# A change to a kernel

A Trainium2 kernel in raw Bass. Each change is traced through the code before it is run; then its result is given, and at the end why.

## The inputs

From the reference program:

~~~python
D_MODEL = 1024
BATCH = 1
SEQ = 256
DEPTH = 2
EPS = 1e-6
D_FF = -(-8 * D_MODEL // (3 * 256)) * 256
POOL_WINDOWS = (2, 4, 8, 16)
POOL_WIDTH = D_MODEL // 2
POOL_GROUP = POOL_WIDTH // len(POOL_WINDOWS)
HGRN_HEADS = 4
HGRN_DK = 128
HGRN_DV = (D_MODEL // 2) // HGRN_HEADS
HGRN_CHUNK = 64
HGRN_KW = HGRN_HEADS * HGRN_DK
HGRN_VW = HGRN_HEADS * HGRN_DV
HYB_IN = POOL_WIDTH + 2 * HGRN_KW + 2 * HGRN_VW
HYB_OUT = POOL_WIDTH + HGRN_VW
DIL_GROUPS = ((128, 1), (512, 4), (2048, 16))
ATT_HEADS_PER_GROUP = 8
ATT_HEAD_DIM = 64
ATT_GROUP_WIDTH = ATT_HEADS_PER_GROUP * ATT_HEAD_DIM
N_ATT_HEADS = len(DIL_GROUPS) * ATT_HEADS_PER_GROUP
ATT_QKV = 3 * len(DIL_GROUPS) * ATT_GROUP_WIDTH
ATT_OUT = ATT_GROUP_WIDTH
REL_BUCKETS = 32
REL_MAX_DIST = 2048
N_HYB = (DEPTH + 1) // 2
N_ATT = DEPTH // 2
D_MIX = D_MODEL
FOX_HEADS = 8
FOX_HEAD_DIM = 64
FOX_WIDTH = FOX_HEADS * FOX_HEAD_DIM
Q_BLOCK = 128
S5_WIDTH = D_MIX - FOX_WIDTH
S5_GROUP = 16
S5_STATE = 64
def setup_inputs(seed=0):
    out = dict(first_inputs(seed))
    for name, value in second_inputs(seed + 1).items():
        if name != "x":
            out[name + "_2"] = value
    return out
def setup_inputs(seed=0):
    import zlib
    import numpy as np
    out = dict(_drawn_inputs(seed))
    spreads = {}
    factors = {'s5_a_re_2': 64.0,
     's5_a_im_2': 33.464,
     's5_log_dt_2': 41.136,
     's5_b_re_2': 40.496,
     's5_b_im_2': 38.424,
     's5_c_re_2': 51.176,
     's5_c_im_2': 43.112,
     's5_b_glu_2': 52.529,
     'mlstm_conv_b_2': 27.375,
     'mlstm_i_bias_2': 36.987,
     'moe_b_group_2': 22.079,
     'moe_b_expert_2': 26.955}
    for name, (base, spread) in spreads.items():
        noise = np.random.default_rng([zlib.crc32(name.encode()), seed]).standard_normal(out[name].shape)
        drawn = base * np.exp(spread * noise) if base else spread * noise
        out[name] = jnp.asarray(drawn.astype(out[name].dtype))
    for name, factor in factors.items():
        out[name] = (out[name] * factor).astype(out[name].dtype)
    return out
~~~

## The kernel

This version passes the check below. Parts that the changes do not touch are left out, as marked.

~~~python
import math
from contextlib import ExitStack
import numpy as np
import concourse.bass as bass
from concourse import mybir
ALU = mybir.AluOpType
ACTF = mybir.ActivationFunctionType
F32 = mybir.dt.float32
F32R = mybir.dt.float32r
I32 = mybir.dt.int32
AX = mybir.AxisListType
P = 128
S = 256
D = 1024
# ... lines 15 to 22 left out
ARENA = 16128
# ... lines 24 to 27 left out
TWO_PI = 2.0 * math.pi
# ... lines 29 to 39 left out
    out, at = {}, 0
# ... lines 41 to 48 left out
def weight_plan():
# ... lines 50 to 55 left out
        for at, count in ranges:
# ... lines 57 to 67 left out
    def rows(name, count):
# ... lines 69 to 114 left out
PLAN, FIRST = weight_plan()
# ... lines 116 to 135 left out
    at = 1
# ... lines 137 to 153 left out
        at = last + (4 if p < 5 else 5)
# ... lines 155 to 162 left out
    piece.update((x, 22) for x in ADA_BEHIND_LEVELS)
    place, count, before, load = [], [], [], {}
# ... lines 165 to 191 left out
    place, count, before = [], [], []
    last, times, near, far = {}, {}, 0, 0
    for n, (_, kind, _, _, _) in enumerate(PLAN):
# ... lines 195 to 206 left out
RAW_PLACE, RAW_COUNT, RAW_BEFORE = raw_plan()
class Sig:
    def __init__(self, sem):
        self.sem, self.n = sem, 0
class Own:
# ... lines 212 to 219 left out
    def frees(self, ins, u):
        sem, n = u.free
        ins.then_inc(sem, 1)
        self.last = (sem, n)
        return self.last
    def wait(self, at=None):
        sem, n = at or self.last
        self.e.wait_ge(sem, n)
class Use:
    def __init__(self, b, fill, free, before, piece):
        self.b, self.fill, self.free, self.before, self.piece = b, fill, free, before, piece
class Ring:
    def __init__(self, base, fill, free):
        self.base, self.fill, self.free = base, fill, free
        size = len(fill)
        self.i, self.filled, self.freed, self.prior, self.uses = 0, [0] * size, [0] * size, [None] * size, {}
    def take(self, tag, piece, k=1, fill=None, free=None):
        size = len(self.fill)
        b = (self.i + (-self.i) % k) % size
        self.i = (b + k) % size
        before = []
        for j in range(b, b + k):
            if self.prior[j] and self.prior[j] not in before:
                before.append(self.prior[j])
        last = b + k - 1
        if fill is None:
            self.filled[last] += 1
            fill = (self.fill[last], self.filled[last])
        if free is None:
            self.freed[last] += 1
            free = (self.free[last], self.freed[last])
        u = Use(self.base + b, fill, free, before, piece)
        for j in range(b, b + k):
            self.prior[j] = free
        assert tag not in self.uses, tag
        self.uses[tag] = u
        return u
def v3(ap, n):
    return ap.rearrange("p (a b) -> p a b", a=n)
def v4(ap, n, m):
    return ap.rearrange("p (a b c) -> p a b c", a=n, b=m)
def rep(ap, n):
    return ap.unsqueeze(1).to_broadcast([ap.shape[0], n, ap.shape[1]])
def wide(ap, n):
    return ap.unsqueeze(2).to_broadcast([ap.shape[0], ap.shape[1], n])
class Region:
    def __init__(self, t, at, end):
        self.t, self.at, self.end = t, at, end
    def take(self, n):
        at = self.at
        self.at += n
        assert self.at <= self.end, (self.at, self.end)
        return self.t[:, at:at + n]
def build(nc, a, out):
    ctx = ExitStack()
    with ctx:
# ... lines 276 to 287 left out
        XT = sb("XT", 2048)
        XHL = sb("XHL", 4096, F32R)
        GHF = plain("GHF", 2048)
        GH = sb("GH", 2048, F32R)
        GLF = plain("GLF", 2048)
        GL = sb("GL", 2048, F32R)
        ACC = sb("ACC", 1024)
        AD = sb("AD", 2048)
        T1R = rounded("T1R", 2048)
        T1 = sb("T1", 2048)
        T2R = rounded("T2R", 2048)
        T2 = sb("T2", 2048)
        RS = sb("RS", 1024)
# ... lines 301 to 304 left out
        AR = sb("AR", ARENA)
# ... lines 306 to 321 left out
        s_gh, s_gl = sig("s_gh_made"), sig("s_gl_made")
        ring = Ring(0, [sig(f"s_bank{i}_filled").sem for i in range(4)], [sig(f"s_bank{i}_free").sem for i in range(4)])
# ... lines 324 to 327 left out
        def par(name, a0=0, n=None, p=P):
            at, w = PO[name]
            n = w - a0 if n is None else n
            return PR[0:p, at + a0:at + a0 + n]
        def cst(name, a0=0, n=None, p=P):
            at, w = CO[name]
            n = w - a0 if n is None else n
            return CT[0:p, at + a0:at + a0 + n]
        ident, onesd = cst("ident"), cst("onesd")
        xhl = v4(XHL[:, :], 2, 8)
        xh, xl = xhl[:, 0], xhl[:, 1]
        gh, gl = v3(GH[:, :], 8), v3(GL[:, :], 8)
# ... lines 340 to 345 left out
        def bank(b, lo=0, hi=512, p=P, p0=0):
            t = PSA if b < 4 else PSB
            o = (b % 4) * 512
            return t[p0:p0 + p, o + lo:o + hi]
# ... lines 350 to 370 left out
        GLB, at = {}, 0
# ... lines 372 to 395 left out
        tmps = {j: [v3(AR[:, x + 512 * i:x + 512 * i + 512], 2) for i in range(2)] for j, x in tmp_at.items()}
        aux2 = AR[:, 6144:6144 + AN - 1024]
        r = Region(AR, 0, ARENA)
        btab = r.take(6144)
        aqf, akf = v3(r.take(3072), 12), v3(r.take(3072), 12)
        avt = v3(r.take(3072), 2)
        apts = [T2[:, 768:1536], r.take(768)]
        aSb = [T1[:, 0:768], T1[:, 768:1536], T2[:, 0:768]]
        aot = GHF[:, 1024:2048]
        r = Region(AR, 0, ARENA)
        YS, fqf, fuf = (v3(r.take(1024), 4) for _ in range(3))
        glu = [v3(AR[:, r.at + 1024 * x:r.at + 1024 * x + 1024], 2) for x in range(2)]
        fkf, fvt = v3(r.take(1024), 4), v3(r.take(1024), 2)
# ... lines 409 to 423 stand in the diff
        mvt, mog = v3(r.take(2048), 2), v3(r.take(2048), 8)
        mpad, macc = [r.take(260) for _ in range(4)], [r.take(256) for _ in range(4)]
        mlf, mg, mmr, mwk = (r.take(256)[0:8, :] for _ in range(4))
        mSb, mDb = [r.take(256) for _ in range(3)], [r.take(256) for _ in range(2)]
        mpts = [r.take(256) for _ in range(2)]
        mnm, mem = SM[:, 500:532], SM[:, 532:564]
        mden, mrd = SM[:, 564:580], SM[:, 580:596]
        r = Region(ARR, 0, ARENA)
        eouts = [(r.take(1024), r.take(1024)) for _ in range(3)] + [
            (t[:, 0:1024], t[:, 1024:2048]) for t in (T2R,)]
        eperm_at = r.at
        eperm = [r.take(256) for _ in range(NJOB)]
# ... lines 436 to 472 left out
        s_s5a, s_s5d, s_s5b, s_s5p = sig("s_s5_act"), sig("s_s5_dve"), sig("s_s5_blk"), sig("s_s5_pool")
        s_trig, s_ang, s_grot, s_ys = (sig(f"s_{n}_made") for n in ("trig", "ang", "grot", "ys"))
# ... lines 475 to 481 left out
        s_s5r = sig("s_s5_read")
        s_ot, s_rx, s_glum, s_em = (sig(f"s_{n}_made") for n in ("ot", "route", "glum", "em"))
# ... lines 484 to 495 left out
        def _(e):
            taken = [0]
            def mm(o, l, r, start, stop, skip=False):
                return e.matmul(o, l, r, start=start, stop=stop, skip_group_check=skip)
# ... lines 500 to 503 left out
            def use(tag, k=1, of=ring, fill=None, free=None):
                u = of.take(tag, taken[0] - 1, k, fill, free)
                for sem, n in u.before:
                    e.wait_ge(sem, n)
                return u
# ... lines 509 to 622 left out
            def into_features(stage, src, by, ready, each=1):
                st = STAGE[stage]
                for j in range(8):
# ... lines 626 to 630 left out
                    for m in range(2):
                        to, part = bank(u.b, o + m * P, o + m * P + P), src[:, m * 1024 + j * P:m * 1024 + j * P + P]
# ... lines 633 to 635 left out
            def into_features_by_tiles(st, by, ready, between):
                us = [use(("tp", st, j), free=(s_t2.sem, 8 * st + j + 2)) for j in range(0, 8, 2)]
                for m in range(2):
                    e.wait_ge(*ready[m])
                    for j in range(8):
                        o, at = j % 2 * 256 + m * P, m * 1024 + j * P
                        to, part = bank(us[j // 2].b, o, o + P), XT[:, at:at + P]
                        t = e.transpose(to, part, ident) if by is None else mm(to, part, by[:, m, :], True, True)
                        if m and j % 2:
                            t.then_inc(us[j // 2].fill[0], 1)
# ... lines 646 to 706 left out
            def turn_out(stage, src, tiles):
                us = [use((stage, "tf", f), free=(s_gl.sem, GLB[stage] + f // 2 + 1)) for f in range(0, 4, 2)]
# ... lines 709 to 872 left out
            def turn_heads(g):
                if g:
                    e.wait_ge(s_gl.sem, GLB["att"] + 1)
# ... lines 876 to 884 left out
            def early_rows(m, x):
                if not early:
                    early.extend(piece() for _ in range(2))
                    e.wait_ge(s_gl.sem, GLB["att"] + 1)
# ... lines 889 to 913 left out
            early_rows(1, 0)
# ... lines 915 to 929 stand in the diff
            e.wait_ge(s_foxg.sem, 16)
            for k in range(8):
                e.wait_ge(s_t2.sem, 8 * STAGE["fox"] + k + 1)
                t = mm(bank(u.b, 0, 256, p=8), foxg[:, k, :], t2[:, k, :], k == 0, k == 7)
            t.then_inc(u.fill[0], 1)
            def s5_in(i):
# ... lines 936 to 953 stand in the diff
                e.wait_ge(*pring.uses["pt", 16 + i].free)
                for kt in range(qt + 1):
                    t = mm(bank(4 + qt, h * 64, h * 64 + 64), fpts[i % 2][:, kt * P:(kt + 1) * P],
# ... lines 957 to 972 stand in the diff
                h, qt = divmod(i, 2)
# ... lines 974 to 977 left out
                mm(bank(u.b, n - P, n), ident, cst("causal"), True, False, skip=True)
                t = mm(bank(u.b, 0, n), fq_at[h % 2][:, h // 2, qt * P:qt * P + P], fk_at[h % 2][:, h // 2, 0:n],
                       False, True, skip=True)
# ... lines 981 to 988 stand in the diff
                    if (i - 2) % 8 == 0:
# ... lines 990 to 993 left out
                if i == 0:
                    features(("fq", 1), "fox")
                if i == 2:
# ... lines 997 to 1004 stand in the diff
            def gate_units(us, ks):
                for s, u in enumerate(us):
                    for f in range(2):
                        for k in ks:
                            ff = 2 * s + f
                            t = mm(bank(u.b, f * 256, f * 256 + 256), glu[k // 2][:, k % 2, ff * P:ff * P + P],
                                   YS[:, k, :], k == f == 0, k == 3, skip=True)
                    if 3 in ks:
                        t.then_inc(u.fill[0], 1)
            for s in range(2):
                down(s, GLB["fox"] + 1, s == 0, False)
# ... lines 1016 to 1027 stand in the diff
                busy(2)
                u = use((("moe", l), "ranks"))
# ... lines 1030 to 1053 left out
            def moe(l):
# ... lines 1055 to 1072 left out
                def turn_product(i):
                    u = use((stage, "turned", i), free=(s_gl.sem, GLB[stage] + i + 1))
# ... lines 1075 to 1078 left out
                def expert_down(i):
# ... lines 1080 to 1084 left out
                    for kk in range(2):
                        n, h, lo = piece()
                        e.wait_ge(s_gl.sem, GLB[stage] + i + 1)
# ... lines 1088 to 1172 left out
            def mls_value(i):
                h, qt = divmod(i, 2)
                bb = 4 + (h // 2) % 2
# ... lines 1176 to 1218 left out
        def _(e):
            A = Own(e, s_act)
            high, known = [0], [0]
            def act(o, i, f, bias=0.0, scale=1.0, accum=None):
                if accum is None:
                    return e.activation(o, i, f, bias=bias, scale=scale)
                return e.activation(o, i, f, bias=bias, scale=scale, accum_out=accum)
# ... lines 1226 to 1234 left out
            def filled(u):
                if u.piece >= 0:
                    hi_to(u.piece + LOOK)
                e.wait_ge(*u.fill)
# ... lines 1239 to 1293 left out
            def keep_turned(i, n, dst, val):
# ... lines 1295 to 1299 left out
                e.copy(dst[:, 0:n * P], PSB[:, o:o + n * P]).then_inc(u.free[0], 1)
# ... lines 1301 to 1349 left out
            def gate(stage, i):
                u, tmp = ring.uses[stage, "g", i], tmps[STAGE[stage]][i % 2]
                filled(u)
                if i >= 2:
                    e.wait_ge(s_gl.sem, GLB[stage] + i - 1)
# ... lines 1355 to 1410 left out
            s_dt, s_mag, s_th, s_nn, s_cs, s_sn = s5c[0:6]
            half = cst("half", 0, 1)
            for i in range(NF):
                gate(("ffn", 1), i)
                if i == 0:
                    A(act(s_dt, par("ldt"), ACTF.Exp), s_s5a)
                if i == 3:
                    e.wait_ge(s_s5d.sem, 1)
                    A(act(s_mag, s_mag, ACTF.Exp), s_s5a)
                    e.wait_ge(s_s5d.sem, 2)
                    act(s_sn, s_th, ACTF.Sin)
# ... lines 1422 to 1434 stand in the diff
                    A.wait()
                    act(sS[i - 7], sS[i - 7], ACTF.Sin)
                    A(act(sC[i - 7], sC[i - 7], ACTF.Sin, scale=-1.0, bias=half), s_trig)
                high_of(("ffn", 1), i)
            post(3, ("ffn", 1))
            for x in (GHF, GLF):
                A(act(v3(x[:, :], 16), ident.unsqueeze(1).to_broadcast([P, 16, P]), ACTF.Copy, scale=0.0))
            A.wait()
            for j in range(8):
                keep_features(STAGE["fox"], j, 1.0, 0.0)
# ... lines 1445 to 1448 left out
                A(act(x, x, ACTF.Ln, bias=1.0), s_lsa)
            def s5_in(i):
# ... lines 1451 to 1460 stand in the diff
                    A(e.copy(dst[x][o:o + 8, :, :], src(x)), s_rows)
            A.wait()
            head_rows(fq_at, lambda x: ident[0:8, x:8:2].unsqueeze(2).to_broadcast([8, 4, 256]))
            filled(ring.uses["fgate"])
            log_sigmoid(0, fcw)
            def keep_projected(name, half, dst):
                u = ring.uses[name, half]
                filled(u)
                if name in ("fq", "fk"):
                    for x in range(2):
                        here = slice(64 * x, 64 * x + 64)
                        t = act(dst[x][here, 2 * half:2 * half + 2, :], v3(bank(u.b, p=64, p0=64 * x), 2), ACTF.Copy,
                                scale=0.125 if name == "fq" else 1.0)
                        if x:
                            A.frees(t, u)
# ... lines 1476 to 1491 stand in the diff
                    h, qt = divmod(i, 2)
                    n, c = P * (qt + 1), 8 * qt + h
                    u = ring.uses["fs", i]
                    filled(u)
                    sbf = fSb[i % 3][:, 0:n]
                    e.wait_ge(s_neg.sem, 16 + i + 1)
# ... lines 1498 to 1505 stand in the diff
                    keep_projected("fq", 1, fq_at)
                if i == 2:
                    keep_projected("fk", 1, fk_at)
                if i == 5:
                    keep_projected("fv", 1, fvt)
# ... lines 1511 to 1521 stand in the diff
                act(fqf[:, 2 * s, :], bank(u.b, 0, 256), ACTF.Sigmoid, bias=par("bglu", 2 * s, 1))
# ... lines 1523 to 1529 stand in the diff
                def gathered(tile):
                    u = ring.uses[stage, "in", tile]
                    filled(u)
                    for half in range(2):
                        A(e.copy(xh[:, 4 * half:4 * half + 4, tile * P:tile * P + P], v3(bank(u.b + half), 4)), s_xhj)
                def placed(tile):
                    u = ring.uses[stage, "places", tile]
                    filled(u)
                    A(e.copy(eperm[tile * (NJOB - 1)], bank(u.b, 0, 256)))
                    A.frees(e.copy(etab[tile], bank(u.b, 256, 264)), u)
# ... lines 1540 to 1679 left out
        def _(e):
# ... lines 1681 to 1683 left out
            def ts(o, i, s1, s2, op0, op1=None):
                if op1 is None:
                    return e.tensor_scalar(o, i, s1, None, op0)
                return e.tensor_scalar(o, i, s1, s2, op0, op1)
            def stt(o, i, s, j, op0, op1):
                return e.scalar_tensor_tensor(out=o, in0=i, scalar=s, in1=j, op0=op0, op1=op1)
            def tt(o, i, j, op):
                return e.tensor_tensor(o, i, j, op)
            def red(o, i, op):
                return e.tensor_reduce(o, i, AX.X, op)
            def scan(o, x, y, op0, op1):
                return e.tensor_tensor_scan(o, x, y, 0.0, op0, op1)
            def lo_to(n):
                while low[0] <= min(n, KNOWN[known[0]]):
                    m = low[0]
                    low[0] += 1
                    e.wait_ge(s_hi.sem, m + 1)
                    V(tt(lo_slot(m), raw_slot(m), hi_slot(m).bitcast(F32), ALU.subtract), s_lo)
                    for x in ADA_STEP.get(m, ()):
                        ada_step(x)
                    if m in ADA_END:
                        ada_end(ADA_END[m])
                    for g in meanwhile:
                        next(g, None)
            def filled(u):
                if u.piece >= 0:
                    lo_to(u.piece + LOOK)
                e.wait_ge(*u.fill)
# ... lines 1712 to 1848 left out
            def layer_norm_by_tiles(k):
# ... lines 1850 to 1854 left out
                def centred(m, gain):
                    tile, by = slice(m * 1024, m * 1024 + 1024), nmu[:, m:m + 1]
# ... lines 1857 to 1894 left out
            def low_of(made, a_, b_, src):
                e.wait_ge(s_gh.sem, made)
                V(tt(gl[:, a_:b_, :], src, gh[:, a_:b_, :].bitcast(F32), ALU.subtract), s_gl)
# ... lines 1898 to 1967 left out
            for li, h in enumerate(levels):
                us = [(pring if li % 2 else ring).uses["lev", li, half] for half in range(2)]
# ... lines 1970 to 1987 left out
                for half, u in enumerate(us):
                    dst = Am[:, 4 * half:4 * half + 4, :]
# ... lines 1990 to 2084 left out
            for i in range(16):
# ... lines 2086 to 2104 left out
                if i == 14:
                    lo_to(ends[2] - 1)
            normalize_heads(1)
# ... lines 2108 to 2113 stand in the diff
                c3 = TWO_PI - c1 - c2
                V.wait()
                V(ts(n, x, 1.0 / TWO_PI, ROUND, ALU.mult, ALU.add))
                V.wait()
                V(ts(n, n, ROUND, None, ALU.subtract))
                for c in (c1, c2, c3):
                    V.wait()
                    V(stt(x, n, -c, x, ALU.mult, ALU.add))
                V.wait()
                V(ts(x, x, 3.1415925, -3.1415925, ALU.min, ALU.max), s_s5d)
            def angles():
                c1 = 6.28125
                c2 = 0.0019350051879882812
                c3 = TWO_PI - c1 - c2
                n = An_n
                for i in range(4):
# ... lines 2130 to 2166 stand in the diff
                V(e.reciprocal(dn, dn))
                V(tt(zre, lre, are, ALU.mult))
                V(tt(x0, lim, aim, ALU.mult))
                V(tt(zim, lim, are, ALU.mult))
                V(tt(x1, lre, aim, ALU.mult))
                V.wait()
                V(tt(zre, zre, x0, ALU.add))
                V(tt(zim, zim, x1, ALU.subtract))
                V.wait()
                V(tt(zre, zre, dn, ALU.mult))
# ... lines 2177 to 2216 stand in the diff
                low_of_product(("ffn", 1), i)
                if i == 1:
# ... lines 2219 to 2221 left out
            for _ in setup:
                pass
            post(3, ("ffn", 1))
            def log_sigmoid(k, x, w, ahead=-1):
                V.wait()
                V(stt(w, x, -1.0, x, ALU.mult, ALU.min), s_lsd)
                lo_to(ahead)
# ... lines 2229 to 2232 left out
            V.frees(ts(fcf, bank(u.b, 0, 256, p=8), par("fb", 0, 1, p=8), None, ALU.add), u)
# ... lines 2234 to 2237 left out
            V(scan(fcw, fcf, fcw, ALU.add, ALU.add))
            V.wait()
            V(ts(fcf, fcw, -1.0, None, ALU.mult), s_cpos)
            def s5_skip(i):
                u = ring.uses["s5y", i]
# ... lines 2243 to 2278 stand in the diff
                    yield
            states = s5_states()
            for n in range(FIRST["fox"] + 2, FIRST["fox"] + 8):
                lo_to(n + LOOK)
                next(states)
            for i in range(16):
                h, qt = divmod(i, 2)
                n, c = P * (qt + 1), 8 * qt + h
                u = ring.uses["fs", i]
                filled(u)
# ... lines 2289 to 2312 stand in the diff
                re = rl[:, :, 4:20].rearrange("p m (g e) -> p m g e", g=4)
                def onehot(o, x, top, sig=None):
                    V.wait()
                    V(tt(o, x, wide(top, 4), ALU.is_equal))
# ... lines 2317 to 2321 left out
                    V(tt(o, o, wide(r_m1, 4), ALU.is_equal), sig)
# ... lines 2323 to 2352 left out
                V(ts(r_tile, cst("tt", 0, NJOB), r_a, None, ALU.is_gt))
# ... lines 2354 to 2397 left out
                    V(ts(epick[tile][:, m * P:m * P + P], cst("tt", 0, P), r_q[:, m:m + 1], -float(P * tile),
                         ALU.subtract, ALU.is_equal), s_pick)
# ... lines 2400 to 2418 left out
            def moe(l):
                stage = ("moe", l)
                route(l)
                for i in range(NTURN + 1):
                    j, x = divmod(i, 4)
                    if i:
                        u = ring.uses[stage, "turned", i - 1]
                        filled(u)
                        e.wait_ge(s_gh.sem, GLB[stage] + i)
# ... lines 2428 to 2494 left out
            for i in range(16):
# ... lines 2496 to 2523 left out
                if i == 14:
                    low_of(GLB["mls"] + 1, 0, 4, mog[:, 0:4, :])
            for x in (4, 6):
                lo_to(ends[STAGE["mls"]] - 10 + x)
                heads_out(x)
                low_of(GLB["mls"] + x // 2, x, x + 2, mog[:, x:x + 2, :])
            layer_norm_by_tiles(2)
            moe(1)
            layer_norm_by_tiles(3)
        @block.gpsimd
# ... lines 2534 to 2540 stand in the diff
                name, kind, at, c, half = PLAN[n]
                if RAW_BEFORE[n] is not None:
                    e.wait_ge(s_lo.sem, RAW_BEFORE[n] + 1)
                dst, landed = raw_slot(n), s_raw[RAW_PLACE[n]]
# ... lines 2545 to 2556 left out
                elif kind == "n":
                    e.dma_start(dst, m.rearrange("o p n -> (o p) n")[half * P:half * P + P, :]).then_inc(landed.sem, 16)
                elif kind == "c":
                    e.dma_start(v3(dst, 8), m[:, c:c + P].rearrange("(k p) n -> p k n", p=P)).then_inc(landed.sem, 16)
# ... lines 2561 to 2563 left out
                else:
                    e.dma_start(dst, m[c:c + P, 0:1024]).then_inc(landed.sem, 16)
# ... lines 2566 to 2572 left out
            def load_ada(x):
# ... lines 2574 to 2581 left out
                elif i == 29:
                    e.wait_ge(s_gh.sem, 1)
# ... lines 2584 to 2587 left out
            def row(dst, r, at, landed):
                n = dst.shape[1]
                e.dma_start(dst, a["rows"][r:r + 1, at:at + n].to_broadcast([P, n])).then_inc(landed.sem, 16)
            def gate_rows(n):
                e.wait_ge(s_xl.sem, 8 * (n + 1))
                row(RS[:, :], n, 0, s_gate)
                for half in range(2):
                    row(post_row[half], 4 + n, 512 * half, s_gate)
            def norm_rows(k):
# ... lines 2597 to 2603 stand in the diff
            rows_at.update({FIRST["moe", 0] - NRAW: (norm_rows, 0), FIRST["moe", 0] + 20: (norm_rows, 1),
                            FIRST["mls"] + 20: (norm_rows, 2), FIRST["moe", 1] + 20: (norm_rows, 3)})
# ... lines 2606 to 2661 left out
        at, n = CO[name]
# ... lines 2663 to 2694 left out
def kernel(**inputs):
# ... lines 2696 to 2706 left out
        at, n = PO[name]
# ... lines 2708 to 2733 left out
    ct, ax = shape_constants()
    at = AO["relb"][0]
    ax[0:32, at:at + 24] = f["rel_bias"]
    nc = bacc.Bacc("TRN2", target_bir_lowering=False, num_devices=1)
    rows = np.concatenate([f["ada_b"].reshape(4, 3, D)[:, 2], f["norm_post"].reshape(4, D),
# ... lines 2739 to 2754 left out
~~~

## The check

Each version is built for the chip and then run in the instruction-level simulator with its race detector on. The run must end, and the outputs must be finite and agree with the reference within bounds. A version can fail by a data race, a semaphore race, a deadlock, NaN or inf, wrong values, a read of memory that it has not written, or a refusal by the build. The simulator fills memory that was never written with NaN and refuses most reads of bytes that still belong to an earlier tile.

## Change 1, to the kernel above

~~~diff
--- before.py
+++ after.py
@@ -409,15 +409,25 @@
         fcf, fcw = r.take(256)[0:8, :], r.take(256)[0:8, :]
         fot = AR[:, r.at + 256:r.at + 1280]
         fSb, fpts = [r.take(256) for _ in range(3)], [r.take(256) for _ in range(2)]
-        sC, sS = ([v3(r.take(1024), 4) for _ in range(4)] for _ in range(2))
-        s5c = [r.take(16) for _ in range(13)]
+        fpr = v3(AR[:, r.at:r.at + 1024], 4)
+        sC, sS = ([v3(r.take(512), 4) for _ in range(4)] for _ in range(2))
+        BT2, CT2 = ([v3(r.take(512), 4) for _ in range(2)] for _ in range(2))
+        blk2 = r.take(1024)
+        DBt = v3(r.take(128), 4)
+        s5c = [r.take(16) for _ in range(16)]
+        r = Region(AR, 15312, ARENA)
         foxg, mlsg = v3(r.take(64), 8), r.take(128)
-        blk = AR[:, 1024:2048]
-        An_n = fkf
+        blk, cblk = AR[:, 1024:2048], AR[:, 2048:3072]
+        An_n = v3(AR[:, 3072:3584], 4)
         BT = [v3(AD[:, 512 * x:512 * x + 512], 4) for x in range(2)]
         CTt = [v3(AD[:, 1024 + 512 * x:1536 + 512 * x], 4) for x in range(2)]
-        Br, Bi, sGr, sGi = (v3(x, 4) for x in (T1[:, 0:1024], T1[:, 1024:2048], T2[:, 0:1024], T2[:, 1024:2048]))
-        sHr, Nn = v3(RS[:, :], 4), v3(ACC[:, :], 4)
+        s5v = [v4(T1[:, 1024 * x:1024 * x + 1024], 2, 4) for x in range(2)]
+        sGr, sGi = v3(T2[:, 0:512], 4), v3(T2[:, 512:1024], 4)
+        sHr, Nn = v3(RS[:, 0:512], 4), v3(ACC[:, 0:512], 4)
+        def by_parity(ap):
+            return ap.rearrange("p a (k e) -> p a e k", e=2)
+        def parity(ap):
+            return ap.rearrange("p a (e k) -> p a e k", e=2)
         fq_at, fk_at = (tuple(v3(x[:, 1024 * y:1024 * y + 1024], 4) for y in range(2)) for x in (GHF, GLF))
         r = Region(AR, 0, ARENA)
         mqk = [v3(r.take(2048), 8) for _ in range(2)]
@@ -915,15 +925,24 @@
             down_by_tiles(range(2, 4), [GLB["att"] + 2] * 2, True, att_sums, between=lambda: early_rows(1, 1))
             pre(3)
             def s5_blocks(at):
-                for k, (where, src) in enumerate(((15, lambda r, i: blk[:, r * 512 + i * P:r * 512 + i * P + P]),
-                                                  (27, lambda r, i: v4(blk, 2, 4)[:, r, i, :]))):
+                for k, (where, src) in enumerate(((9, cblk), (18, blk), (21, blk2))):
                     if at == where:
                         e.wait_ge(s_s5b.sem, 1 + k)
                         for r in range(2):
                             u = use(("s5t", k, r))
                             for i in range(4):
-                                t = e.transpose(bank(u.b, i * P, i * P + P), src(r, i), ident)
+                                t = e.transpose(bank(u.b, i * P, i * P + P), v4(src, 2, 4)[:, r, i, :], ident)
                             t.then_inc(u.fill[0], 1)
+                if at == 24:
+                    u = use("s5db")
+                    e.wait_ge(*ring.uses["s5t", 0, 1].free)
+                    for i in range(4):
+                        for r in range(2):
+                            for jj in range(4):
+                                c = r * 512 + i * P + 32 * jj
+                                t = mm(bank(u.b, 32 * i, 32 * i + 32, p=32, p0=32 * jj), blk[:, c:c + 32],
+                                       CTt[r][:, i, 32 * jj:32 * jj + 32], r == 0, r == 1, skip=True)
+                    t.then_inc(u.fill[0], 1)
             gated(("ffn", 1), NF, s5_blocks)
             into_features_by_tiles(STAGE["fox"], None, [(s_xn.sem, 14), (s_xn.sem, 16)], 9)
             u = use("fgate")
@@ -936,18 +955,28 @@
                 for pair in range(2):
                     us = [use(("s5b", i, 2 * pair + x)) for x in range(2)]
                     for r in range(2):
-                        for x, u in enumerate(us):
-                            rows = slice(64 * pair + 32 * x, 64 * pair + 32 * x + 32)
-                            t = mm(bank(u.b, r * 256, r * 256 + 256), BT[r][rows, i, :], fuf[rows, i, :], True, True)
-                            if r:
-                                t.then_inc(u.fill[0], 1)
+                        for odd, by in enumerate((BT2[r], BT[r])):
+                            for x, u in enumerate(us):
+                                rows = slice(64 * pair + 32 * x, 64 * pair + 32 * x + 32)
+                                t = mm(bank(u.b, r * P, r * P + P), by[rows, i, :], fuf[rows, i, odd * P:odd * P + P],
+                                       odd == 0, odd == 1, skip=True)
+                                if r and odd:
+                                    t.then_inc(u.fill[0], 1)
             def s5_out(i):
                 u = use(("s5y", i))
                 e.wait_ge(s_grot.sem, i + 1)
-                for x, (r, src) in enumerate(((0, sHr), (0, Nn), (1, sC[i]), (1, sS[i]))):
+                states = ((0, sHr), (0, Nn), (1, sC[i]), (1, sS[i]))
+                for x, (r, src) in enumerate(states):
                     for jj in range(4):
-                        t = mm(bank(u.b, 0, 256, p=32, p0=32 * jj), CTt[r][:, i, 32 * jj:32 * jj + 32], src[:, jj, :],
-                               x == 0, x == 3, skip=True)
+                        mm(bank(u.b, P, 2 * P, p=32, p0=32 * jj), CTt[r][:, i, 32 * jj:32 * jj + 32], src[:, jj, :],
+                           x == 0, x == 3, skip=True)
+                for jj in range(4):
+                    mm(bank(u.b, 0, P, p=32, p0=32 * jj), DBt[32 * jj:32 * jj + 32, i, :],
+                       fuf[32 * jj:32 * jj + 32, i, 0:P], True, False, skip=True)
+                for x, (r, src) in enumerate(states):
+                    for jj in range(4):
+                        t = mm(bank(u.b, 1, P, p=32, p0=32 * jj), CT2[r][:, i, 32 * jj:32 * jj + 32],
+                               src[:, jj, 0:P - 1], False, x == 3, skip=True)
                 t.then_inc(u.fill[0], 1)
             def fox_value(i):
                 h, qt = divmod(i, 2)
@@ -957,16 +986,19 @@
                            fvt[:, kt, h * 64:h * 64 + 64], kt == 0, kt == qt)
                 t.then_inc(s_val.sem, 1)
             features(("fu", 0), "fox")
-            for k in range(2):
+            for k in range(3):
                 e.wait_ge(*ring.uses["s5t", k, 1].free)
             e.wait_ge(*ring.uses["fu", 0].free)
             s5_in(0)
             features(("fu", 1), "fox")
+            s5_in(1)
             features(("fq", 0), "fox")
+            e.wait_ge(*ring.uses["fu", 1].free)
             features(("fk", 0), "fox")
-            s5_in(1)
+            s5_in(2)
             tokens(("fv", 0))
-            e.wait_ge(*ring.uses["fu", 1].free)
+            e.wait_ge(s_s5d.sem, 4)
+            e.wait_ge(*ring.uses["s5db"].free)
             wait_sums_read(STAGE["fox"])
             e.wait_ge(s_rows.sem, 4)
             def fox_scores(i):
@@ -981,8 +1013,8 @@
                 t.then_inc(u.fill[0], 1)
             fox_scores(0)
             for i in range(18):
-                if i in (4, 11):
-                    s5_in(2 + i // 7)
+                if i == 3:
+                    s5_in(3)
                 if i < 15:
                     fox_scores(i + 1)
                 if i >= 2:
@@ -997,8 +1029,8 @@
                     features(("fk", 1), "fox")
                 if i == 5:
                     tokens(("fv", 1))
-                if i in (3, 9, 15):
-                    s5_out((i - 3) // 6)
+                if i in (1, 5, 10, 16):
+                    s5_out(i // 5)
             busy(3)
             turn_out("fox", fot, 4)
             busy(4)
@@ -1016,12 +1048,9 @@
             us = [use(("glu", s)) for s in range(2)]
             e.wait_ge(s_glu.sem, 32)
             e.wait_ge(s_ys.sem, 1)
-            gate_units(us, range(3))
+            gate_units(us, range(4))
             down(2, GLB["fox"] + 2, False, False)
-            s5_out(3)
             down(3, GLB["fox"] + 2, False, False)
-            e.wait_ge(s_ys.sem, 2)
-            gate_units(us, [3])
             down_by_tiles(range(4, 8), [GLB["fox"] + 3 + x // 2 for x in range(4)], True)
             layer_norm_and_logits(0)
             def ranks(l):
@@ -1422,13 +1451,17 @@
                     A(act(s_cs, s_th, ACTF.Abs))
                     A.wait()
                     A(act(s_cs, s_cs, ACTF.Sin, scale=-1.0, bias=half), s_s5a)
-                for k, where, dst in ((0, 5, BT), (1, 9, CTt)):
+                for k, where, dst in ((0, 4, CTt), (1, 7, BT), (2, 8, BT2)):
                     if i == where:
                         for r in range(2):
                             u = ring.uses["s5t", k, r]
                             filled(u)
                             e.wait_ge(s_adastep.sem, ada_count(95))
                             A.frees(e.copy(dst[r], v3(bank(u.b), 4)), u)
+                if i == 9:
+                    u = ring.uses["s5db"]
+                    filled(u)
+                    A.frees(e.copy(DBt, v3(bank(u.b, 0, 128), 4)), u)
                 if i >= 7:
                     e.wait_ge(s_ang.sem, i - 6)
                     A(act(sC[i - 7], sS[i - 7], ACTF.Abs))
@@ -1451,10 +1484,9 @@
                 for jj in range(4):
                     u = ring.uses["s5b", i, jj]
                     filled(u)
-                    if i and jj == 0:
-                        e.wait_ge(s_s5r.sem, i)
-                    e.copy(Br[:, jj, :], bank(u.b, 0, 256))
-                    A.frees(e.copy(Bi[:, jj, :], bank(u.b, 256, 512)), u)
+                    if i >= 2 and jj == 0:
+                        e.wait_ge(s_s5r.sem, i - 1)
+                    A.frees(e.copy(s5v[i % 2][:, :, jj, :], v3(bank(u.b, 0, 256), 2)), u)
             def head_rows(dst, src):
                 for x in range(2):
                     o = 64 - 64 * x
@@ -1476,16 +1508,17 @@
                 elif name == "fv":
                     A.frees(e.copy(dst[:, :, half * 256:half * 256 + 256], v3(bank(u.b), 2)), u)
                 else:
-                    A.frees(e.copy(dst[:, 2 * half:2 * half + 2, :], v3(bank(u.b), 2)), u)
+                    A.frees(e.copy(parity(dst[:, 2 * half:2 * half + 2, :]), by_parity(v3(bank(u.b), 2))), u)
             keep_projected("fu", 0, fuf)
             s5_in(0)
             keep_projected("fu", 1, fuf)
+            s5_in(1)
             hi_to(ring.uses["fu", 1].piece + LOOK + 1)
             e.wait_ge(s_cpos.sem, 1)
             head_rows(fk_at, lambda x: fcf.unsqueeze(1).to_broadcast([8, 4, 256]))
             keep_projected("fq", 0, fq_at)
             keep_projected("fk", 0, fk_at)
-            s5_in(1)
+            s5_in(2)
             keep_projected("fv", 0, fvt)
             for i in range(17):
                 if i < 16:
@@ -1498,8 +1531,8 @@
                     if i >= 3:
                         e.wait_ge(*pring.uses["pt", 16 + i - 3].fill)
                     A(act(sbf, bank(u.b, 0, n), ACTF.Exp, bias=mx[:, c:c + 1], accum=den[:, c:c + 1]), s_exp)
-                if i in (4, 11):
-                    s5_in(2 + i // 7)
+                if i == 3:
+                    s5_in(3)
                 if i:
                     keep_turned(16 + i - 1, (i - 1) % 2 + 1, fpts[(i - 1) % 2], 16 + i - 2)
                 if i == 0:
@@ -1511,11 +1544,9 @@
             hi_to(FIRST["fox"] + 19)
             high_out("fox")
             hi_to(FIRST["fox"] + 20)
-            e.wait_ge(*ring.uses["s5y", 2].free)
-            A(act(YS[:, 0:3, :], YS[:, 0:3, :], ACTF.Gelu_apprx_tanh), s_ys)
+            e.wait_ge(*ring.uses["s5y", 3].free)
+            A(act(YS, YS, ACTF.Gelu_apprx_tanh), s_ys)
             hi_to(FIRST["fox"] + 23)
-            e.wait_ge(*ring.uses["s5y", 3].free)
-            A(act(YS[:, 3, :], YS[:, 3, :], ACTF.Gelu_apprx_tanh), s_ys)
             for s in range(2):
                 u = ring.uses["glu", s]
                 filled(u)
@@ -1523,7 +1554,7 @@
                 A.frees(act(fqf[:, 2 * s + 1, :], bank(u.b, 256, 512), ACTF.Sigmoid, bias=par("bglu", 2 * s + 1, 1)), u)
             for s in range(2):
                 e.wait_ge(s_glum.sem, s + 1)
-                A(e.copy(gh[:, 4 + 2 * s:6 + 2 * s, :], fqf[:, 2 * s:2 * s + 2, :]), s_gh)
+                A(e.copy(gh[:, 4 + 2 * s:6 + 2 * s, :], fpr[:, 2 * s:2 * s + 2, :]), s_gh)
             layer_norm_by_tiles(0)
             def moe(l):
                 stage = ("moe", l)
@@ -2108,6 +2139,7 @@
             low_heads(1)
             post(2, "att")
             pre(3)
+            lam, m2, th2 = s5c[13:16]
             def reduce_angle(x, n):
                 c1 = 6.28125
                 c2 = 0.0019350051879882812
@@ -2130,37 +2162,54 @@
                     x = sS[i]
                     V.wait()
                     for jj in range(4):
-                        V(ts(x[:, jj, :], cst("tt"), s5c[2][:, 4 * i + jj:4 * i + jj + 1], None, ALU.mult))
+                        V(ts(x[:, jj, :], cst("tt", 0, P), th2[:, 4 * i + jj:4 * i + jj + 1], None, ALU.mult))
                     yield
                     V.wait()
                     V(ts(n, x, 1.0 / TWO_PI, ROUND, ALU.mult, ALU.add))
                     V.wait()
                     V(ts(n, n, ROUND, None, ALU.subtract))
                     yield
-                    for c in (c1, c2, c3):
+                    for c in (c1, c2):
                         V.wait()
                         V(stt(x, n, -c, x, ALU.mult, ALU.add))
-                        yield
+                    yield
+                    V.wait()
+                    V(stt(x, n, -c3, x, ALU.mult, ALU.add))
                     V.wait()
                     V(ts(x, x, 3.1415925, -3.1415925, ALU.min, ALU.max), s_ang)
                     yield
             def s5_setup():
-                dt, mag, th, nn, cs, sn, lre, lim, dn, zre, zim, x0, x1 = s5c
+                dt, mag, th, nn, cs, sn, lre, lim, dn, zre, zim, x0, x1 = s5c[0:13]
                 are, aim = par("are"), par("aim")
                 e.wait_ge(s_s5a.sem, 1)
                 V(tt(mag, are, dt, ALU.mult), s_s5d)
                 V(tt(th, aim, dt, ALU.mult))
                 yield
                 reduce_angle(th, nn)
+                yield
+                ev, od = cst("half", 1, 1), cst("firsts", 0, 1)
+                for r, nm in enumerate(("cre", "cim")):
+                    cv = v3(par(nm), 4)
+                    sign = 1.0 if r == 0 else -1.0
+                    half_of = v4(cblk, 2, 4)[:, r]
+                    V(ts(half_of[:, :, 0:64], cv, ev, sign, ALU.mult, ALU.mult))
+                    V(ts(half_of[:, :, 64:128], cv, od, sign, ALU.mult, ALU.mult), s_s5b if r else None)
+                    yield
+                V(ts(th2, th, 2.0, None, ALU.mult))
+                reduce_angle(th2, nn)
+                yield
+                turning = angles()
                 for _ in range(9):
+                    next(turning)
                     yield
                 e.wait_ge(s_s5a.sem, 3)
-                V(tt(lre, mag, cs, ALU.mult))
+                V(tt(lam, mag, cs, ALU.mult))
                 V(tt(lim, mag, sn, ALU.mult))
+                V(tt(m2, mag, mag, ALU.mult))
                 V(tt(dn, are, are, ALU.mult))
                 V(tt(x0, aim, aim, ALU.mult))
                 V.wait()
-                V(ts(lre, lre, -1.0, None, ALU.add))
+                V(ts(lre, lam, -1.0, None, ALU.add))
                 V(tt(dn, dn, x0, ALU.add))
                 yield
                 V.wait()
@@ -2177,40 +2226,48 @@
                 V(tt(zim, zim, dn, ALU.mult))
                 yield
                 bre, bim = v3(par("bre"), 16), v3(par("bim"), 16)
-                bb = [v3(T2[:, 256 * x:256 * x + 256], 16) for x in range(2)]
-                w0, w1 = (v3(T2[:, 512 + 256 * x:768 + 256 * x], 16) for x in range(2))
-                V.wait()
-                V(tt(bb[0], bre, wide(zre, 16), ALU.mult))
-                V(tt(w0, bim, wide(zim, 16), ALU.mult))
+                bb, w, lb = ([v3(T2[:, x + 256 * r:x + 256 * r + 256], 16) for r in range(2)] for x in (0, 512, 1024))
+                def rotated(to, re, im, by_re, by_im):
+                    V.wait()
+                    V(tt(to[0], re, wide(by_re, 16), ALU.mult))
+                    V(tt(w[0], im, wide(by_im, 16), ALU.mult))
+                    yield
+                    V(tt(to[1], im, wide(by_re, 16), ALU.mult))
+                    V(tt(w[1], re, wide(by_im, 16), ALU.mult))
+                    yield
+                    V.wait()
+                    V(tt(to[0], to[0], w[0], ALU.subtract))
+                    V(tt(to[1], to[1], w[1], ALU.add))
+                    yield
+                def in_blocks(dst, src):
+                    V.wait()
+                    for r in range(2):
+                        bv = dst[:, r * 512:(r + 1) * 512].rearrange("p (j e c) -> p j e c", j=16, e=2)
+                        for half in range(2):
+                            o = half * 64
+                            t = e.tensor_copy(bv[o:o + 64, :, half, :], src[r][o:o + 64, :, :])
+                            V(t, s_s5b if r == half == 1 else None)
+                yield from rotated(bb, bre, bim, zre, zim)
+                e.wait_ge(s_s5p.sem, 1)
+                in_blocks(blk, bb)
                 yield
-                V(tt(bb[1], bim, wide(zre, 16), ALU.mult))
-                V(tt(w1, bre, wide(zim, 16), ALU.mult))
+                yield from rotated(lb, bb[0], bb[1], lam, lim)
+                in_blocks(blk2, lb)
                 yield
-                V.wait()
-                V(tt(bb[0], bb[0], w0, ALU.subtract))
-                V(tt(bb[1], bb[1], w1, ALU.add))
+                yield from turning
+                c2 = [v3(x, 16) for x in (T2[:, 0:512], T2[:, 512:1024])]
+                ct = [v3(AD[:, 1024 + 512 * x:1536 + 512 * x], 16) for x in range(2)]
+                ct2 = [x.rearrange("p i (j c) -> p (i j) c", j=4) for x in CT2]
+                e.wait_ge(*ring.uses["s5t", 0, 1].free)
+                V(tt(ct2[0], ct[0], wide(lam, 32), ALU.mult))
+                V(tt(c2[0], ct[1], wide(lim, 32), ALU.mult))
                 yield
-                e.wait_ge(s_s5p.sem, 1)
-                V.wait()
-                for r in range(2):
-                    bv = blk[:, r * 512:(r + 1) * 512].rearrange("p (j e c) -> p j e c", j=16, e=2)
-                    for half in range(2):
-                        t = e.tensor_copy(bv[half * 64:half * 64 + 64, :, half, :], bb[r][half * 64:half * 64 + 64, :, :])
-                        V(t, s_s5b if r == half == 1 else None)
-                turning = angles()
-                for _ in range(16):
-                    next(turning)
-                    yield
-                cblk = v4(blk, 2, 4)
-                ev, od = cst("half", 1, 1), cst("firsts", 0, 1)
-                e.wait_ge(*ring.uses["s5t", 0, 1].fill)
-                for r, nm in enumerate(("cre", "cim")):
-                    cv = v3(par(nm), 4)
-                    sign = 1.0 if r == 0 else -1.0
-                    V(ts(cblk[:, r, :, 0:64], cv, ev, sign, ALU.mult, ALU.mult))
-                    V(ts(cblk[:, r, :, 64:128], cv, od, sign, ALU.mult, ALU.mult), s_s5b if r else None)
-                    yield
-                yield from turning
+                V(tt(ct2[1], ct[1], wide(lam, 32), ALU.mult))
+                V(tt(c2[1], ct[0], wide(lim, 32), ALU.mult))
+                yield
+                V.wait()
+                V(tt(ct2[0], ct2[0], c2[0], ALU.add))
+                V(tt(ct2[1], ct2[1], c2[1], ALU.subtract), s_s5d)
             setup = s5_setup()
             for i in range(NF):
                 product(("ffn", 1), i)
@@ -2243,36 +2300,34 @@
                 filled(u)
                 V.frees(stt(YS[:, i, :], fuf[:, i, :], par("s5d", i, 1), bank(u.b, 0, 256), ALU.mult, ALU.add), u)
             def s5_states():
-                mag = s5c[1]
                 e.wait_ge(s_trig.sem, 4)
                 for i in range(4):
                     C, Sn = sC[i], sS[i]
+                    Br, Bi = (s5v[i % 2][:, r] for r in range(2))
                     e.wait_ge(*ring.uses["s5b", i, 3].free)
                     V.wait()
                     V(tt(sGr, Br, C, ALU.mult))
                     V(tt(sGi, Bi, C, ALU.mult))
-                    yield
                     V(tt(Bi, Bi, Sn, ALU.mult))
-                    V.wait()
-                    V(tt(sGr, sGr, Bi, ALU.add))
                     yield
                     V(tt(Br, Br, Sn, ALU.mult))
                     V.wait()
+                    V(tt(sGr, sGr, Bi, ALU.add))
                     V(tt(sGi, sGi, Br, ALU.subtract), s_s5r)
+                    yield
+                    V.wait()
+                    for jj in range(4):
+                        m = m2[:, 4 * i + jj:4 * i + jj + 1].to_broadcast([P, P])
+                        V(scan(sGr[:, jj, :], m, sGr[:, jj, :], ALU.mult, ALU.add))
+                        V(scan(sGi[:, jj, :], m, sGi[:, jj, :], ALU.mult, ALU.add))
+                        if jj == 1:
+                            yield
                     if i:
                         s5_skip(i - 1)
                     yield
                     V.wait()
-                    for jj in range(4):
-                        m = mag[:, 4 * i + jj:4 * i + jj + 1].to_broadcast([P, 256])
-                        V(scan(sGr[:, jj, :], m, sGr[:, jj, :], ALU.mult, ALU.add))
-                        V(scan(sGi[:, jj, :], m, sGi[:, jj, :], ALU.mult, ALU.add))
-                        if jj % 2:
-                            yield
-                    V.wait()
                     V(tt(sHr, sGr, C, ALU.mult))
                     V(stt(Nn, sGi, -1.0, Sn, ALU.mult, ALU.mult))
-                    yield
                     V.wait()
                     V(tt(C, sGi, C, ALU.mult))
                     V(tt(Sn, sGr, Sn, ALU.mult), s_grot)
@@ -2289,24 +2344,19 @@
                 V(e.tensor_reduce(mx[:, c:c + 1], bank(u.b, 0, n), AX.X, ALU.max, negate=True), s_neg)
                 next(states, None)
             lo_to(FIRST["fox"] + 18)
-            next(states, None)
+            for _ in states:
+                pass
+            s5_skip(3)
             normalize_out(fot, 32)
             lo_to(FIRST["fox"] + 19)
             low_out("fox")
-            next(states, None)
-            next(states, None)
-            for n in range(FIRST["fox"] + 20, FIRST["fox"] + 23):
-                next(states, None)
-                lo_to(n)
-            for _ in states:
-                pass
             lo_to(FIRST["fox"] + 23)
-            s5_skip(3)
             for s in range(2):
                 lo_to(ring.uses["glu", s].piece + LOOK)
                 e.wait_ge(*ring.uses["glu", s].free)
-                V(tt(fqf[:, 2 * s:2 * s + 2, :], fqf[:, 2 * s:2 * s + 2, :], YS[:, 2 * s:2 * s + 2, :], ALU.mult), s_glum)
-                low_of(GLB["fox"] + 3 + s, 4 + 2 * s, 6 + 2 * s, fqf[:, 2 * s:2 * s + 2, :])
+                here = slice(2 * s, 2 * s + 2)
+                V(tt(by_parity(fpr[:, here, :]), parity(fqf[:, here, :]), parity(YS[:, here, :]), ALU.mult), s_glum)
+                low_of(GLB["fox"] + 3 + s, 4 + 2 * s, 6 + 2 * s, fpr[:, here, :])
             layer_norm_by_tiles(0)
             def route(l):
                 rg = rl[:, :, 0:4]
@@ -2534,7 +2584,8 @@
         def _(e):
             G = Own(e, s_pool)
             e.wait_ge(s_y.sem, 12)
-            G(e.memset(blk, 0.0), s_s5p)
+            e.memset(blk, 0.0)
+            G(e.memset(blk2, 0.0), s_s5p)
         @block.sync
         def _(e):
             def load_raw(n):
@@ -2597,7 +2648,7 @@
                 if k:
                     e.wait_ge(s_upd.sem, k)
                 else:
-                    e.wait_ge(s_ys.sem, 2)
+                    e.wait_ge(s_ys.sem, 1)
                 row(ln_g, 8 + k, 0, s_lnrow)
                 row(ln_b, 12 + k, 0, s_lnrow)
             rows_at = {FIRST[STAGES[n]] + ROWS_LOADED: (gate_rows, n) for n in range(4)}
~~~

### Trace

1. Hunks in order.
 - Regions: `sC`, `sS` shrink to 512; new `BT2`, `CT2`, `blk2`, `DBt`, `fpr`, `cblk`; `s5c` grows to 16; T1 becomes the double buffer `s5v`; parity views appear.
 - PE: `s5_blocks` moves to steps 9, 18, 21 and gains `s5db` at 24; `s5_in` and `s5_out` work on 128 columns; the calls move; `gate_units` runs once.
 - ACT: `s5t` drains at i = 4, 7, 8, `s5db` at 9; `s5v` writes; one gelu; `gh` is copied from `fpr`.
 - DVE: doubled angle, `m2`, `lb`, CT2, new yields, states on 128 columns.
 - Pool: a second memset. SP: `s_ys` wait 2 becomes 1.

2. Space. Eight old tables of 1024 plus 13*16 = 208 make 8400. The new `Region(AR, 15312, ARENA)` fits a table base of 15312 − 8400 = 6912, which also follows from 3072 + 2048 + 512 + 1280. New: sC/sS 6912–11008, BT2 to 12032, CT2 to 13056, blk2 to 14080, DBt to 14208, s5c to 14464. That is below `foxg` at 15312, whose place is unchanged. `fpr` 6912–7936 covers sC[0] and sC[1].

3. Is the algebra right? Over odd times, h(2k+1) = λ²h(2k−1) + λB·u(2k) + B·u(2k+1). `s5_in` pairs `BT2` with odd = 0 (even samples first in `fuf`) and `BT` with odd = 1. The scan uses `m2` and the tables use `th2`. Even outputs are Cλh(2k−1) + CB·u(2k), with `bank(u.b, 1, P)` fed by `src[:, jj, 0:P - 1]`: 127 columns on both sides, and column 0 gets only CB·u, as a zero state requires. With CTt[1] = −cim, `ct2[0]` = cre·lam − cim·lim and `ct2[1]` = −cim·lam − cre·lim; both are right.

4. Are the PSUM flags right in `s5_out`? Columns 128–255 finish all four x first. `DBt` then starts in the same quadrants, which clears the bits of the finished group; the Trainium skill's PSUM page says only bits are cleared, so the data stays. DBt sets bits on columns 0–127, and CT2 adds there with start False. In `s5_in`, r = 0 even starts, odd adds, then r = 1 even starts after r = 0 is complete. In `s5db`, i closes r = 1 before i + 1 starts. No open group is cleared. The different row tiles of DBt write different quadrants.

5. Parity shapes. `by_parity(v3(bank,2))` is [128,2,2,128], and `parity(dst)` the same. `s5_skip`, gelu, `gate_units` and `fqf` all stay in parity order. `by_parity(fpr)` = parity(fqf)·parity(YS) restores time order, and both `low_of` and ACT's `gh` copy read `fpr`. ACT's copy waits on `s_glum`.

6. Semaphore counts. `s_s5d`: mag 1, th 2, th2 3, last CT2 op 4. ACT waits 1 and 2, PE waits 4. `s_s5b`: cblk 1, blk 2, blk2 3, matching `1 + k`. `s_ys` ends at 1, and all printed waits ask for 1. `s_s5a` 3 is still three increments.

7. `s5v` reuse: ACT's i = 2 waits `s_s5r` 1, set by the last read of buffer 0; i = 3 waits 2. `s_s5r` sits on the sGi subtract, after the in-place Bi and Br products. Buffer i = 1 is filled before state 0 finishes, in other bytes.

8. Can the state generator deadlock? Five yields per i: call 5 gives grot 1, call 10 grot 2, 15 grot 3, 20 grot 4; skips fall in calls 9, 14, 19. Six calls precede the loop, so loop trip t makes call 7 + t. Grot 2, 3, 4 fall at trips 3, 8, 13; skips 0, 1, 2 at trips 2, 7, 12. PE `s5_out` runs at 1, 5, 10, 16 with i//5 = 0, 1, 2, 3. Skip 0 needs PE trip 1, skip 1 trip 5, skip 2 trip 10. Output 1 at trip 5 needs DVE trip 3, which needs scores 3 from PE trip 2. Output 3 at trip 16 needs DVE trip 13. No cycle. The last skip is explicit after the loop.

9. Inputs to those calls. `s5_in(2)` on ACT waits for call 2, made before the loop; call 2 needs only `s5b` 0. `s5_in(3)` on ACT at trip 3 waits `s_s5r` 2, made by call 7 at trip 0. State 3 begins at call 16, trip 9. PE's order fu0, in0, fu1, in1, fq0, fk0, in2, fv0 equals ACT's order. `s5_in(1)` reads `fuf[:, 1]`, filled by fu0; `s5_in(2)` follows the wait on fu1. Bank held by `s5y`1: four later ring uses come round at scores 10, while the free needs scores 7 only.

10. sHr overwrite: state i writes sHr after `s5_skip(i-1)`, which waits for the fill at the last matmul of output i − 1. `fpr` over sC[0] and sC[1] is written after skip 3, so PE has read them.

11. New operands and first writers. BT2: PE waits for all three `s5t` frees. DBt: waits for `s5db` free. CT2: `s_s5d` 4. `s5db` reads CTt after `s5t` 0 free and blk after `s_s5b` 2. `blk` and `blk2` memsets share one increment on the second; each Pool core clears its own partitions in order, so the second's completion covers the first.

12. Does a missing wait break DVE? `V(ts(th2, th, 2.0, None, ALU.mult))` reads `th` with no `V.wait()` directly before it, while the clamp of `th` was DVE's own. Two pairs of cblk operations and three yields, each returning to `lo_to` work with its `s_hi` wait, lie between. The skill's VectorE page reports that one intervening DVE operation removes the stale read, so the values are sound. Whether the detector sees an ordering depends on `product` and ada lines left out. This stays a residual risk. Elsewhere the read-after-write pairs have waits: `rotated`, `in_blocks`, the state sums, the scans and the CT2 sums.

13. Ring pressure in the gated loop: `s5t` takes two of four banks at step 9, and ACT frees them after gate(4). The old pairs 15/5 and 27/9 suggest three steps per i, giving one more gate of lag. By gates, ups and blocks alone, up 3 and gate 4 fit if the blocks come after gate 3 in the ring; if before it, gate 4 would wrap onto a held bank. The lines of `gated` are left out. Setup call counts (cblk in call 4, blk near 22, blk2 near 26) fit the step positions against the old pace.

14. Whether ffn temporaries occupy AR 2048–3072, now `cblk`, or T2 1024–1536, now `lb`, rests on left-out lines; nothing printed shows a conflict.

15. Weighing: the algebra, flags, counts and schedule close. The riskiest new access is the state overwrite around `s5_out`, closed by the fill wait in `s5_skip(i - 1)`. The residual risks are the `th` read, the longer `s5t` hold and the new bytes for `cblk`; none is shown to fail. The forecast is a pass.

Verdict before the run: it passes the check (chance of passing: 69 in 100).

### Result

The version failed with a data race.

~~~text
RaceCondition: Single-core race (core 0)
READ(AR) without proper synchronization with prior op WRITE(AR) which is DVE instruction #644, but this READ is only synchronized with DVE instructions through #643.
Prior Instruction I-14021 : DVE TensorScalarPtr wait:S[s_dve_step]>=199 out=[dt.float32@AR_set+14240:[[16128, 128], [1, 16]]] in=[dt.float32@AR_set+14240:[[16128, 128], [1, 16]], 3.1415925, -3.1415925] op0=AluOpType.min reverse0=False op1=AluOpType.max reverse1=False apply_transpose=False is_tensor_scalar_addr=False is_scalar_tensor_tensor=False is_tensor_tensor_scan=False negate_second_output=False  update:S[s_s5_dve]++1
Current Instruction I-14032 : DVE TensorScalarPtr out=[dt.float32@AR_set+14448:[[16128, 128], [1, 16]]] in=[dt.float32@AR_set+14240:[[16128, 128], [1, 16]], 2] op0=AluOpType.mult reverse0=False op1=AluOpType.bypass reverse1=False apply_transpose=False is_tensor_scalar_addr=False is_scalar_tensor_tensor=False is_tensor_tensor_scan=False negate_second_output=False  update:S[s_dve_step]++1
~~~

## Trying a fix

Step 12 names this pair: the write is the clamp of `th` (#644, `AR_set+14240`), and the unguarded read makes `th2` at 14448. The read is ordered only through #643. A `V.wait()` directly before it supplies the order; the other printed pairs have waits.

~~~diff
--- before.py
+++ after.py
@@ -2196,4 +2196,5 @@
                     V(ts(half_of[:, :, 64:128], cv, od, sign, ALU.mult, ALU.mult), s_s5b if r else None)
                     yield
+                V.wait()
                 V(ts(th2, th, 2.0, None, ALU.mult))
                 reduce_angle(th2, nn)
~~~

`V.wait()` waits for the newest DVE operation made through `V`, which comes no earlier than the clamp, so the read of `th` is ordered. It waits on work already issued by the same engine and adds no increment, so no count moves and no deadlock can arise. The main risk is a second fault that the first hid, in the placement of `cblk` and `lb` or the longer `s5t` hold, which rests on left-out lines. Chance of passing: 77 in 100.

The patched version deadlocked.

~~~text
DeadlockException: Deadlock detected!
simulate(): machine quiescent with 6 timeline(s) still parked — deadlock:
  Core 0: ACT waits for PE, PE waits for ACT.
  Core 0: ACT is stuck at I-10490 (TensorCopy, kernel.py:1263): s_piece_used (Sem157) is 152 and must be >= 153. PE I-4009 (Matmult, kernel.py:513) would add 1, but comes 15 instructions after I-3993, where PE is stuck; 343 more instructions would add to it.
  Core 0: PE is stuck at I-3993 (EventSemaphore, just before kernel.py:509): s_bank3_free (Sem181) is 31 and must be >= 32. ACT I-10496 (TensorCopy, kernel.py:1460) would add 1, but comes 5 instructions after I-10490, where ACT is stuck; 26 more instructions would add to it.
[cut]
~~~

### A second try, on top of the first

The race is gone; a deadlock that it hid now shows. PE waits for `s_bank3_free` 32. ACT I-10496 at line 1460, the `s5t` copy, would add it, but ACT is stuck earlier at I-10490 until `s_piece_used` reaches 153, which needs PE I-4009, behind PE's wait. The old pairs were 15/5 and 27/9, three steps to a gate. The change has 9/4, 18/7, 21/8 and 24/9: each block reaches the four-bank ring one gate earlier than its copy. `gate` calls `filled`, so `hi_to`, before that copy; likely PE wraps onto the held bank within that extra gate. Step 13 left this open. The repair must restore the pairing. Steps 12, 21, 24 and 27 do so for all four and give DVE more time than moving ACT's copies forward would.

~~~diff
--- before.py
+++ after.py
@@ -926,5 +926,5 @@
             pre(3)
             def s5_blocks(at):
-                for k, (where, src) in enumerate(((9, cblk), (18, blk), (21, blk2))):
+                for k, (where, src) in enumerate(((12, cblk), (21, blk), (24, blk2))):
                     if at == where:
                         e.wait_ge(s_s5b.sem, 1 + k)
@@ -934,5 +934,5 @@
                                 t = e.transpose(bank(u.b, i * P, i * P + P), v4(src, 2, 4)[:, r, i, :], ident)
                             t.then_inc(u.fill[0], 1)
-                if at == 24:
+                if at == 27:
                     u = use("s5db")
                     e.wait_ge(*ring.uses["s5t", 0, 1].free)
~~~

Every block now meets its copy at three steps to a gate, as in the passing version, so ACT should free the banks before PE wraps onto them. Tags, order and counts stay, and `s_s5b` has longer to arrive. The new risks are three neighbouring blocks at 21, 24 and 27 in one ring, the left-out numbering inside `gated`, and faults further on that neither run reached. Chance of passing: 77 in 100.

The patched version passed the check.

The run confirms that `V.wait()` and the later steps pass together; nothing was run on a chip. "The repair must restore the pairing" is a guess at the left-out lines of `gated`. The deadlock message points at line 1460, the copy of the three `s5t` pairs, so the copy of `s5db` is not the one it names; which of the three pairs deadlocked is not shown. Both faults are cured without undoing the change; it gives up only the earlier placing of the transposes and `s5db`, perhaps more than needed.

## Why change 1 failed

The race rule comes from the message: a DVE read of a DVE result needs a wait that covers the write or an explicit drain, and queue order is not enough. In the kernel before the change `th2` did not exist, and `angles` read `s5c[2]` only after `V.wait()`.

For the chip, the Trainium skill's VectorE page says a same-engine read-after-write is not made safe by the drain, but that one intervening DVE operation removed the measured stale reads. At least the four `cblk` operations intervene here, so a stale `th` is not expected. The page gives a measurement, not a guarantee, so the wait is the sound form.

The deadlock has its own rule: a bank may stay held only as long as its reader can reach the copy that frees it without work that PE does after asking for that bank. The message shows that cycle between PE and ACT. The old placing, 15/5 and 27/9, kept clear of it; how much lag the ring allows rests on left-out lines.

The trace in hindsight. Step 12 found the exact pair and let it go: "The skill's VectorE page reports that one intervening DVE operation removes the stale read, so the values are sound." That speaks to values on a chip, while the check runs a race detector. The step left the detector to left-out lines, although the printed setup has no `V.wait()` from the clamp to the doubling. It also offered `lo_to`'s `s_hi` wait, which orders DVE after other work, not after its own clamp.

Step 13 saw "one more gate of lag" and the condition under which a gate would wrap onto a held bank, then passed on. The run of the first try showed a deadlock of that kind, so this risk was real. The step also miscounted: three yields in `rotated` follow call 16, so `blk` is made in call 20 and `blk2` in call 24, not near 22 and 26. Neither fault turns on that.

Step 15 kept both as residual risks and still forecast a pass. Step 14's overlap with left-out buffers did not show as a fault: the patched version passed with those regions unchanged.

To carry over. When a change adds a DVE read of a value DVE wrote some operations earlier, find a wait that covers that write, for instance on its own increment or, as `V.wait()` does here, on that of a later DVE operation, or an explicit drain; here the intervening DVE operations, yields and waits on other engines' semaphores did not satisfy this race detector. When it moves a use of a shared ring, move the copy that frees the bank with it, or prove that its engine can reach that copy before the ring comes round.
